# A change to a kernel

A Trainium2 kernel in raw Bass. Each change is traced through the code before it is run; then its result is given, and at the end why.

## The inputs

From the reference program:

~~~python
D_MODEL = 1024
BATCH = 1
SEQ = 512
DEPTH = 2
CHUNK = 64
N_EVEN = (DEPTH + 1) // 2
N_ODD = DEPTH // 2
LRU_WIDTH = 512
LRU_BLOCKS = 8
LRU_BLOCK = LRU_WIDTH // LRU_BLOCKS
LRU_CONV = 4
LRU_C = 8.0
SB_HEADS = 8
SB_HEAD_DIM = 64
SB_WIDTH = SB_HEADS * SB_HEAD_DIM
SB_QBLOCK = 128
EVEN_IN = 2 * LRU_WIDTH + 3 * SB_WIDTH
EVEN_MIX = LRU_WIDTH + SB_WIDTH
SW_HEADS = 16
SW_KV_HEADS = 4
SW_GROUPS = SW_HEADS // SW_KV_HEADS
SW_HEAD_DIM = 64
SW_WINDOW = 128
SW_WINDOW_CHUNKS = SW_WINDOW // CHUNK
ODD_IN = (SW_HEADS + 2 * SW_KV_HEADS) * SW_HEAD_DIM
ROPE_THETA = 10000.0
D_FF = 2816
FFN_CONV = 3
RMS_EPS = 1e-6
kernel_name = "hybrid_rglru_stickbreak_swa_convffn"
~~~

The reference program's inputs, by name, type and shape:

~~~text
x: float32 [1, 512, 1024]
positions: int32 [1, 512]
even_w_in: float32 [1, 1024, 2560]
even_conv_w: float32 [1, 4, 512]
even_conv_b: float32 [1, 512]
lru_w_a: float32 [1, 8, 64, 64]
lru_b_a: float32 [1, 8, 64]
lru_w_x: float32 [1, 8, 64, 64]
lru_b_x: float32 [1, 8, 64]
lru_lambda: float32 [1, 512]
even_w_out: float32 [1, 1024, 1024]
odd_w_qkv: float32 [1, 1024, 1536]
odd_sinks: float32 [1, 16]
odd_w_o: float32 [1, 1024, 1024]
ffn_w_up: float32 [2, 1024, 5632]
ffn_conv_w: float32 [2, 3, 5632]
ffn_conv_b: float32 [2, 5632]
ffn_w_down: float32 [2, 2816, 1024]
norm_mix_pre: float32 [2, 1024]
norm_mix_post: float32 [2, 1024]
norm_ffn_pre: float32 [2, 1024]
norm_ffn_post: float32 [2, 1024]
~~~

## The kernel

This version passes the check below. Parts that the changes do not touch are left out, as marked.

~~~python
from contextlib import ExitStack
import numpy as np
import concourse.bass as bass
from concourse import mybir
F32 = mybir.dt.float32
F32R = mybir.dt.float32r
BF16 = mybir.dt.bfloat16
I32 = mybir.dt.int32
ALU = mybir.AluOpType
ACT = mybir.ActivationFunctionType
AX = mybir.AxisListType
P = 128
T = 512
D = 1024
DT = D // P
TT = T // P
LRU = 512
LT = LRU // P
HD = 64
SB_HEADS = 8
F = 2816
FT = F // P
CHUNK = 64
NCH = T // CHUNK
KV = 4
# ... lines 26 to 28 left out
RING = 3
UK = 8
DOWN_K = [(0, 8), (8, 16), (16, FT)]
N_IN, N_OUT, N_UP, N_DOWN, N_QKV = 10, 4, FT, 4 * len(DOWN_K), 6
# ... lines 33 to 47 left out
def group_of(u):
    shift = 0
    for layer in range(2):
        if u >= U_DOWN[layer] + N_DOWN:
            shift += G_SHIFT
        elif u >= U_DOWN[layer]:
            return U_DOWN[layer] - shift + (u - U_DOWN[layer]) // len(DOWN_K)
    return u - shift
# ... lines 56 to 59 left out
    for layer in range(2):
# ... lines 61 to 65 left out
def build(nc, io, out):
    es = ExitStack()
    sem_names = {}
    def sem(name):
        sem_names[name] = es.enter_context(nc.semaphore(name))
        return sem_names[name]
    base = (nc.sbuf_base + 31) // 32 * 32
    where = [base]
    def at(name, shape, dt, offset):
        return nc.alloc_sbuf_tensor_at(name, shape, dt, offset=offset)
# ... lines 76 to 98 left out
    ones_r = place("ones_r", [P, P], F32R)
# ... lines 100 to 115 left out
    tmp0 = where[0]
# ... lines 117 to 120 left out
    big0 = where[0]
# ... lines 122 to 128 left out
    def inbig(name, shape, dt):
        t = at(name, shape, dt, big.at_)
        big.at_ += size(shape, dt)
        assert big.at_ <= where[0], name
        return t
# ... lines 134 to 136 left out
    ang = inbig("ang", [P, T], F32)
    turns = inbig("turns", [P, T], F32)
    angc = inbig("angc", [P, T], F32)
    start_end = big.at_
    gate_w = at("gate_w", [P, 2, LT, P], F32, start_end)
    big.at_ = big0
    y_hi = inbig("y_hi", [P, DT, T], F32R)
    y_lo = inbig("y_lo", [P, DT, T], F32R)
    mix0 = big.at_
    assert start_end + 2 * LT * P * 4 <= mix0
    lru_a = at("lru_a", [P, LT, T], F32, big0 + LT * T * 4)
    lru_th = at("lru_th", [P, LT, T], F32, big0 + (DT + LT) * T * 4)
    qT = inbig("qT", [P, LT, T], F32)
    kT = inbig("kT", [P, LT, T], F32)
    v0 = inbig("v0", [P, TT, LRU], F32)
    att0 = big.at_
    xc = inbig("xc", [P, LT, T], F32)
    gr = inbig("gr", [P, LT, T], F32)
    lru_r = inbig("lru_r", [P, LT, T], F32)
    lru_i = inbig("lru_i", [P, LT, T], F32)
    big.at_ = att0
    SPAN = sum(T - P * j for j in range(TT))
    OFF = [0, T, 2 * T, T + (T - P)]
    z_s = [inbig(f"z_s{b}", [P, SPAN], F32) for b in range(4)]
    sp_lo = [at(f"sp_lo{b}", [P, SPAN], F32R, big.at_ + b * SPAN * 4) for b in range(2)]
    sp = [inbig(f"sp{b}", [P, SPAN], F32) for b in range(2)]
    assert sumsq_at + 2 * SPAN * 4 <= big0
# ... lines 164 to 170 stand in the diff
    rsw = [[inbig(f"rsw0{b}", [P, T], F32) for b in range(2)]]
    rp.append([at(f"rp1{b}", [P, T], F32, big.at_ + b * T * 4) for b in range(2)])
    rsw.append([at(f"rsw1{b}", [P, T], F32, big.at_ + (2 + b) * T * 4) for b in range(2)])
    prob = [inbig(f"prob{b}", [P, 8, P], F32) for b in range(2)]
    probT = [inbig(f"probT{b}", [P, 8, P], F32) for b in range(2)]
    m_tok = at("m_tok", [P, TT, D], F32, m_at)
    x_tok = at("x_tok", [P, TT, D], F32, m_at + TT * D * 4)
    last_gain = at("last_gain", [P, D], F32, tables_at)
    ps = es.enter_context(nc.psum_tensor("ps", [P, 8 * T], F32))
    def bank(b, n=1):
        return ps[:, T * b:T * (b + n)]
    def group_banks(g):
        return 6 if g == N_IN - 1 else 2 * (g % 3)
    const_in, vec_in, pos_in, gates_in, sink_in = (sem(n) for n in (
        "const_in", "vec_in", "pos_in", "gates_in", "sink_in"))
    x_loaded = [sem(f"x_loaded{q}") for q in range(4)]
    first_in = [sem(f"first_in{n}") for n in range(8)]
    first_hi, first_lo, pregain_in = sem("first_hi"), sem("first_lo"), sem("pregain_in")
    w_loaded = [sem(f"w_loaded{s}") for s in range(RING)]
    w_hi_done, w_lo_done, unit_done, group_evac = (sem(n) for n in (
        "w_hi_done", "w_lo_done", "unit_done", "group_evac"))
    zeroed, consts_cast, vec_mm, vec_done, xt_mm, xt_copied = (sem(n) for n in (
        "zeroed", "consts_cast", "vec_mm", "vec_done", "xt_mm", "xt_copied"))
    hx_hi_done, hx_ready, post_t, x_new, m_first = (sem(n) for n in (
        "hx_hi_done", "hx_ready", "post_t", "x_new", "m_first"))
    sq_done, sum_done, ms_mm, std_done, rcol_done, diag_done, bc_mm, rbc_done = (sem(n) for n in (
        "sq_done", "sum_done", "ms_mm", "std_done", "rcol_done", "diag_done", "bc_mm", "rbc_done"))
    setup_v, setup_a = sem("setup_v"), sem("setup_a")
    xc_center, xc_tap, gate_mm, gate_act, lru_act, lru_dve = (sem(n) for n in (
        "xc_center", "xc_tap", "gate_mm", "gate_act", "lru_act", "lru_dve"))
    y_hi_done, y_ready = sem("y_hi_done"), sem("y_ready")
    z_mm, z_copied, abs_done, exp_done, ln_done, sp_done, sp_hi_done, sp_lo_done = (sem(n) for n in (
        "z_mm", "z_copied", "abs_done", "exp_done", "ln_done", "sp_done", "sp_hi_done", "sp_lo_done"))
    cum_mm, t_done, w_done, av_mm = (sem(n) for n in ("cum_mm", "t_done", "w_done", "av_mm"))
    scaled, center, tapped, gelu_done, prod_done, g_hi_done, g_ready = (sem(n) for n in (
        "scaled", "center", "tapped", "gelu_done", "prod_done", "g_hi_done", "g_ready"))
# ... lines 207 to 213 stand in the diff
        "last_gain_in", "xtok_mm", "xtok_copied", "mtok_mm", "mtok_sq", "mtok_done"))
    tok_sum, tok_std, tok_rms, out_done, stored = (sem(n) for n in ("tok_sum", "tok_std", "tok_rms", "out_done", "stored"))
    PHASES = [U_IN, U_OUT[0], U_UP[0], U_DOWN[0], U_QKV, U_OUT[1], U_UP[1], U_DOWN[1]]
    FFN_TAPS = V_ROWS0
    def ffn_vec(layer, what, j):
        return FFN_TAPS + V_ROWSF * layer + 2 * FT * what + j
    def gain(which, layer, i):
        c = 16 * which + 8 * layer + i
        return vec[:, c:c + 1]
# ... lines 223 to 231 left out
    def first_piece(n):
        return n % 2, slice(2 * (n // 2), 2 * (n // 2) + 2)
# ... lines 234 to 240 left out
    def swap_halves(queue, i, b):
        queue.wait_ge(rope_raw, 2 * i + b + 1)
# ... lines 243 to 246 left out
    def _(sp_):
        def slot_free(u, i=None, per=0):
            if i is not None:
                sp_.wait_ge(unit_done, i * per + (u - RING + 1))
            elif u >= RING:
                sp_.wait_ge(unit_done, u - RING + 1)
        def load(u, src, dst=None):
            s = u % RING
            sp_.dma_start(w_raw[s][:] if dst is None else dst, src).then_inc(w_loaded[s], 16)
# ... lines 256 to 265 left out
        sp_.dma_start(const[:], io["consts"]).then_inc(const_in, 16)
        xv = io["x"][0].rearrange("(t p) d -> p t d", p=P)
        for q in range(4):
            sp_.dma_start(x_in[:, :, 256 * q:256 * q + 256], xv[:, :, 256 * q:256 * q + 256]).then_inc(x_loaded[q], 16)
            if q == 0:
                sp_.dma_start(vrow[0:16, 0, :], io["norm_mix_pre"].rearrange("l (i c) -> (l i) c", c=P)).then_inc(pregain_in, 16)
# ... lines 272 to 282 left out
        for src, n in rows:
            sp_.dma_start(vrow[row:row + n, 0, :], src).then_inc(vec_in, 16)
            row += n
        for layer in range(2):
# ... lines 287 to 289 left out
            sp_.dma_start(vrow[0:2 * n, 1 + 2 * layer, :], wv[0:2 * n]).then_inc(vec_in, 16)
            sp_.dma_start(vrow[0:n, 2 + 2 * layer, :], wv[2 * n:3 * n]).then_inc(vec_in, 16)
            sp_.dma_start(vrow[n:2 * n, 2 + 2 * layer, :], bv).then_inc(vec_in, 16)
        load_cols(2, w_in, order[2])
        sp_.dma_start(pos_i[:], io["positions"][0:1, :].broadcast_to([P, T])).then_inc(pos_in, 16)
        sp_.dma_start(sink_row[:], io["odd_sinks"][0:1, :].broadcast_to([P, 16])).then_inc(sink_in, 16)
        sp_.wait_ge(zeroed, 1)
        for g, name in enumerate(("lru_w_a", "lru_w_x")):
            wv = io[name][0].rearrange("(i a) c d -> a c i d", a=2)
            for a in range(2):
                sp_.dma_start(gate_w[64 * a:64 * a + 64, g, :, 64 * a:64 * a + 64], wv[a]).then_inc(gates_in, 16)
        for u in range(3, N_IN):
            load_cols(u, w_in, order[u])
        for layer in range(2):
            if layer == 1:
                for j, c0 in enumerate((D, 0, 256)):
                    load_cols(U_QKV + j, w_qkv, c0)
                def swap(i):
                    swap_halves(sp_, i, 0)
                load_cols(U_QKV + 3, w_qkv, 512)
                load_cols(U_QKV + 4, w_qkv, 768)
                swap(0)
                swap(1)
                load_cols(U_QKV + 5, w_qkv, D + KV * HD)
# ... lines 314 to 321 stand in the diff
                sp_.wait_ge(v_raw, 4)
                sp_.dma_start(v1s[0:64, 1:TT, :], v1[64:128, 0:TT - 1, :]).then_inc(v_shift, 16)
                sp_.dma_start(v1s[64:128, 1:TT, :], v1[0:64, 1:TT, :]).then_inc(v_shift, 16)
            w_o = (io["even_w_out"], io["odd_w_o"])[layer][0]
            for j in range(2 * layer, N_OUT):
                load_cols(U_OUT[layer] + j, w_o, 256 * j)
            if layer == 1:
                sp_.dma_start(last_gain[:], io["norm_ffn_post"][1:2, :].broadcast_to([P, D])).then_inc(last_gain_in, 16)
# ... lines 330 to 336 left out
            with sp_.Fori(0, 6) as i:
# ... lines 338 to 342 left out
            with sp_.Fori(0, 4) as i:
                for c, (k0, k1) in enumerate(DOWN_K):
                    u = U_DOWN[layer] + c
                    slot_free(u, i, RING)
                    src = w_down[k0 * P:k1 * P, bass.ds(i * 256, 256)].rearrange("(k p) n -> p k n", p=P)
                    load(u, src, whole(u % RING, k1 - k0))
        for t in range(TT):
            for h in range(2):
                half = slice(h * D // 2, (h + 1) * D // 2)
                sp_.wait_ge(out_done, 2 * t + h + 1)
                sp_.dma_start(out[0, P * t:P * t + P, half], m_tok[:, t, half]).then_inc(stored, 16)
        sp_.wait_ge(stored, 16 * 2 * TT)
    @block.gpsimd
# ... lines 356 to 361 stand in the diff
                    if n:
                        pool.wait_ge(ms_mm, n)
                    ins = pool.tensor_tensor(sumsq[:], sq[0][:], sq[1][:], ALU.add)
                else:
                    pool.wait_ge(sum_done, N_SUMS * n + i - 1)
                    ins = pool.tensor_tensor(sumsq[:], sumsq[:], sq[i % 2][:], ALU.add)
                ins.then_inc(sum_done, 1)
    @block.scalar
    def _(act):
        def split_hi(u, k=UK, i=None, per=RING, cnt=0):
            s = u % RING
            at_ = loaded_at(u)
            act.wait_ge(w_loaded[s], at_ if i is None else i * cnt + at_)
            act.activation(w_hi[s][:, 0:k], w_raw[s][:, 0:k], ACT.Copy).then_inc(w_hi_done, 1)
# ... lines 376 to 381 left out
        def root(n):
            act.wait_ge(ms_mm, n + 1)
            act.activation(std[:], bank(7)[:, 0:TT], ACT.Sqrt, scale=1.0 / D, bias=eps).then_inc(std_done, 1)
        eps = narrow[:, 9, 0:1]
        def first_split_hi(n):
            u, ks = first_piece(n)
            act.wait_ge(first_in[n], 16)
            act.activation(w_hi[u][:, ks], w_raw[u][:, ks], ACT.Copy).then_inc(piece_signal(n, first_hi, w_hi_done), 1)
        for i in range(DT):
# ... lines 391 to 393 left out
            act.activation(hx_hi[:, i, :], x[:, i, :], ACT.Identity, scale=gain(0, 0, i)).then_inc(hx_hi_done, 1)
# ... lines 395 to 419 left out
        def sb_out(ti):
            act.wait_ge(av_mm, 2 * ti + 2)
            act.activation(y_hi[:, LT + ti, :], bank(6 + ti % 2), ACT.Copy).then_inc(y_hi_done, 1)
        def sb_hi(h):
            act.wait_ge(sp_done, h + 1)
            act.activation(sp_hi[h % 2][:], sp[h % 2][:], ACT.Copy).then_inc(sp_hi_done, 1)
        act.wait_ge(vec_done, 2)
        for u in range(N_IN):
# ... lines 428 to 436 left out
            if 2 <= u < 6:
                t = u - 2
                for b, (dst, bias) in enumerate(((lru_r, V_BA), (lru_i, V_BX))):
                    act.wait_ge(gate_mm, 2 * t + b + 1)
                    act.activation(dst[:, t, :], bank(6 + b), ACT.Sigmoid, bias=col(bias + t)).then_inc(gate_act, 1)
# ... lines 442 to 455 left out
            if u == 7:
                act.wait_ge(lru_dve, 4 + LT + 1)
                act.activation(y_hi[:, 0:LT, :], lru_r[:], ACT.Copy).then_inc(y_hi_done, 1)
# ... lines 459 to 462 left out
        for h in range(SB_HEADS):
# ... lines 464 to 470 left out
            if h == 2:
                split_hi(U_OUT[0] + 2)
        sb_out(SB_HEADS // 2 - 1)
        def boundary(bi, n, which, layer, u):
            root(n)
            for i in range(DT):
                act.wait_ge(x_new, DT * bi + i + 1)
                act.activation(hx_hi[:, i, :], x[:, i, :], ACT.Identity, scale=gain(which, layer, i)).then_inc(hx_hi_done, 1)
                square(n + 1, i, x[:, i, :])
            split_hi(u + 2)
            root(n + 1)
        def out_projection(layer, n):
            for j in range(N_OUT):
                u = U_OUT[layer] + j
# ... lines 485 to 493 stand in the diff
                act.wait_ge(m_first, 4 * (n // 2) + mp + 1)
            else:
                act.wait_ge(unit_done, u + 1)
            square(n, 2 * mp + b, bank(group_banks(group_of(u)) + b))
        def ffn_up(layer, j, u, i=None):
            f = FT * layer + j
            g = group_of(u)
# ... lines 501 to 509 left out
            if v is not None:
                split_hi(v, i=i, cnt=32)
# ... lines 512 to 514 left out
            act.activation(tile_(g_hi, j), cv[:], ACT.Copy).then_inc(g_hi_done, 1)
        def token_squares(u, mp, b):
            if b == 0:
                act.wait_ge(mtok_mm, mp + 1)
                if mp:
                    act.wait_ge(mtok_sq, TT * mp)
            else:
                act.wait_ge(unit_done, u + 1)
            for t in (2 * b, 2 * b + 1):
                c0 = T * group_banks(group_of(u)) + 256 * t
                act.activation(sq[b][:, 256 * (t % 2):256 * (t % 2) + 256], ps[:, c0:c0 + 256], ACT.Square, accum_out=narrow[:, t, mp:mp + 1]).then_inc(mtok_sq, 1)
        def ffn(layer):
            for j in range(3):
                ffn_up(layer, j, U_UP[layer] + j)
            with act.Fori(0, 5) as i:
                for j in range(RING):
                    ffn_up(layer, i * RING + (3 + j), U_UP[layer] + 3 + j, i)
            for j in range(18, FT):
                ffn_up(layer, j, U_UP[layer] + j)
# ... lines 534 to 558 stand in the diff
        boundary(1, 3, 0, 1, U_QKV)
        swap_halves(act, 0, 1)
        split_hi(U_QKV + 3)
        swap_halves(act, 1, 1)
        for k in range(2, N_QKV - 1):
            split_hi(U_QKV + k + 2)
            swap_halves(act, k, 1)
        for c in range(NCH + 2):
            if c < NCH:
                kw = HD if c == 0 else P
# ... lines 569 to 572 left out
                bk = bank(sw_banks(c), 2).rearrange("p (e k) -> p e k", k=P)
                for e in range(8):
                    act.activation(prob[c % 2][:, e, 0:kw], bk[:, e, 0:kw], ACT.Exp, bias=narrow[:, o, e:e + 1],
                                   accum_out=narrow[:, o + 1, e:e + 1]).then_inc(p_done, 1)
                act.activation(narrow[:, o + 2, 0:8], narrow[:, o + 3, 0:8], ACT.Exp).then_inc(ex_done, 1)
            if c == 0:
                act.wait_ge(unit_done, U_QKV + N_QKV)
                for t in range(TT):
                    c0 = T * group_banks(group_of(U_QKV + N_QKV - 1)) + 256 * t
                    act.activation(v1[:, t, :], ps[:, c0:c0 + 256], ACT.Identity, scale=rcol[:, t:t + 1]).then_inc(v_raw, 1)
            if c < 2:
                split_hi(U_OUT[1] + 1 + c)
            if 1 <= c <= NCH:
                d = c - 1
                kw = HD if d == 0 else P
                for q in range(2):
# ... lines 589 to 591 left out
                    act.activation(probT[d % 2][0:kw, 4 * q:4 * q + 4, :], bank(4 + q).rearrange("p (e k) -> p e k", k=P)[0:kw],
                                   ACT.Copy).then_inc(pt_copied, 1)
            if c >= 2:
                d = c - 2
                act.wait_ge(o_mm, d + 1)
                act.activation(y_hi[:, :, CHUNK * d:CHUNK * d + CHUNK],
                               bank(6 + d % 2).rearrange("p (k t) -> p k t", t=CHUNK), ACT.Copy).then_inc(y_hi_done, 1)
# ... lines 599 to 605 left out
    def _(dve):
        def split_lo(u, k=UK, i=None):
            s = u % RING
            dve.wait_ge(w_hi_done, u + 1 if i is None else i * RING + (u + 1))
            dve.tensor_tensor(w_lo[s][:, 0:k], w_raw[s][:, 0:k], w_hi[s][:, 0:k], ALU.subtract).then_inc(w_lo_done, 1)
# ... lines 611 to 619 left out
        def spread(n):
            dve.wait_ge(bc_mm, n + 1)
            dve.tensor_copy(rbc[:], bank(6)).then_inc(rbc_done, 1)
# ... lines 623 to 633 left out
        dve.tensor_copy(vec[:, 0:16], bank(5)[:, 0:16]).then_inc(vec_done, 1)
        dve.wait_ge(vec_done, 1)
        for i in range(DT):
            dve.wait_ge(xt_mm, i + 1)
            dve.tensor_copy(x[:, i, :], bank(6 + i % 2)).then_inc(xt_copied, 1)
# ... lines 639 to 645 left out
        dve.tensor_copy(vec[:, 16:V_ROWS0 + 2 * V_ROWSF], bank(5)[:, 16:V_ROWS0 + 2 * V_ROWSF]).then_inc(vec_done, 1)
# ... lines 647 to 652 left out
        chain = sem("setup_chain")
# ... lines 654 to 697 left out
        def lru_inputs():
# ... lines 699 to 703 left out
            dve.scalar_tensor_tensor(out=lru_r[:], in0=lru_r[:], scalar=1.0, in1=lru_th[:], op0=ALU.add, op1=ALU.mult).then_inc(lru_dve, 1)
        def lru_scan():
# ... lines 706 to 708 left out
            for t in range(LT):
                dve.tensor_tensor_scan(out=xc[:, t, :], data0=lru_a[:, t, :], data1=lru_i[:, t, :], initial=0.0,
                                       op0=ALU.mult, op1=ALU.add).then_inc(lru_dve, 1)
# ... lines 712 to 714 left out
        def sb_z(h):
# ... lines 716 to 718 left out
            dve.tensor_copy(z_s[h % 4][:], bank(0, 3)[:, 0:SPAN]).then_inc(z_copied, 1)
        def sb_t(h):
            dve.wait_ge(cum_mm, h + 1)
            dve.tensor_tensor(z_s[h % 4][:], z_s[h % 4][:], bank(3, 3)[:, 0:SPAN], ALU.subtract).then_inc(t_done, 1)
        def sb_out(ti):
            dve.wait_ge(y_hi_done, 1 + ti + 1)
            dve.tensor_tensor(y_lo[:, LT + ti, :], bank(6 + ti % 2), y_hi[:, LT + ti, :], ALU.subtract).then_inc(y_ready, 1)
        def sb_softplus(h):
            dve.wait_ge(ln_done, h + 1)
            dve.scalar_tensor_tensor(out=sp[h % 2][:], in0=z_s[h % 4][:], scalar=0.0, in1=sp[h % 2][:], op0=ALU.max, op1=ALU.add).then_inc(sp_done, 1)
# ... lines 729 to 731 left out
        for u in range(N_IN):
# ... lines 733 to 737 left out
            if u < 2:
# ... lines 739 to 743 left out
                for s in range(1, 4):
                    for b in range(2):
# ... lines 746 to 750 left out
                        dve.scalar_tensor_tensor(out=xc[:, t, s:], in0=(ug, uv)[b][:, 0:T - s], scalar=col(V_CONV + 4 * (3 - s) + t),
                                                 in1=xc[:, t, s:], op0=ALU.mult, op1=ALU.add).then_inc(xc_tap, 1)
            elif u < 8:
                dst = {1: gr, 2: qT, 3: kT}[u // 2]
# ... lines 755 to 786 left out
        for h in range(SB_HEADS):
# ... lines 788 to 796 left out
            if h == 2:
                split_lo(U_OUT[0] + 2)
        sb_out(SB_HEADS // 2 - 1)
        def m_copy(n, u, mp, pair):
            for b in range(2):
                dve.wait_ge(sq_done, DT * n + 2 * mp + b + 1)
                ins = dve.tensor_copy(m[:, 2 * mp + b, :], bank(pair + b))
            ins.then_inc(group_evac, 1)
# ... lines 805 to 830 stand in the diff
            dve.wait_ge(rbc_done, (n + 1) // 2 + 1)
        def ffn_up(layer, j, u, i=None):
            f = FT * layer + j
            g = group_of(u)
            b0 = group_banks(g)
# ... lines 836 to 838 left out
            dve.tensor_tensor(ug[:], bank(b0), rbc[:], ALU.mult).then_inc(scaled, 1)
            dve.tensor_tensor(uv[:], bank(b0 + 1), rbc[:], ALU.mult).then_inc(group_evac, 1)
            for s in (1, 2):
                for b, (src, dst) in enumerate(((ug, cg), (uv, cv))):
# ... lines 843 to 846 left out
                    dve.scalar_tensor_tensor(out=dst[:, s:], in0=src[:, 0:T - s], scalar=col(ffn_vec(layer, 2 - s, j + FT * b)),
                                             in1=dst[:, s:], op0=ALU.mult, op1=ALU.add).then_inc(tapped, 1)
            v = split_at(layer, u)
            if v is not None:
                split_lo(v, i=i)
# ... lines 852 to 856 left out
        def token_gains(u, mp, b):
            if mp == b == 0:
                dve.wait_ge(last_gain_in, 16)
            dve.wait_ge(mtok_sq, TT * mp + 2 * b + 2)
            ts = slice(2 * b, 2 * b + 2)
            if mp == 3:
                dve.tensor_reduce(narrow[:, ts, 4], narrow[:, ts, 0:4], AX.X, ALU.add).then_inc(tok_sum, 1)
            g = last_gain[:, 256 * mp:256 * mp + 256].unsqueeze(1).broadcast_to([P, 2, 256])
            dve.tensor_tensor(m_tok[:, ts, 256 * mp:256 * mp + 256], bank(group_banks(group_of(u)) + b).rearrange("p (t c) -> p t c", t=2),
                              g, ALU.mult).then_inc(mtok_done, 1)
            if mp < 3:
                return
            dve.wait_ge(tok_std, b + 1)
            dve.reciprocal(rcol[:, ts], std[:, ts]).then_inc(tok_rms, 1)
            dve.wait_ge(tok_rms, b + 1)
            dve.wait_ge(mtok_done, 2 * mp + b + 1)
            dve.wait_ge(xtok_copied, DT)
            for t in (2 * b, 2 * b + 1):
                for h in range(2):
                    half = slice(h * D // 2, (h + 1) * D // 2)
                    dve.scalar_tensor_tensor(out=m_tok[:, t, half], in0=m_tok[:, t, half], scalar=rcol[:, t:t + 1],
                                             in1=x_tok[:, t, half], op0=ALU.mult, op1=ALU.add).then_inc(out_done, 1)
        def ffn(layer):
            for j in range(3):
                ffn_up(layer, j, U_UP[layer] + j)
            with dve.Fori(0, 5) as i:
                for j in range(RING):
                    ffn_up(layer, i * RING + (3 + j), U_UP[layer] + 3 + j, i)
            for j in range(18, FT):
                ffn_up(layer, j, U_UP[layer] + j)
# ... lines 887 to 903 stand in the diff
        boundary(1, 3, (3, 0), (0, 1), U_QKV)
        def raw(i):
            u = U_QKV + i
            b0 = group_banks(group_of(u))
            dve.wait_ge(unit_done, u + 1)
            if i >= 2:
                dve.wait_ge(rope_done, 2 * i)
            for b in range(2):
                if i == 0:
                    ins = dve.tensor_tensor(rp[0][b][:], bank(b0 + b), rbc[:], ALU.mult)
                else:
                    ins = dve.scalar_tensor_tensor(out=rp[i % 2][b][:], in0=bank(b0 + b), scalar=SCALE, in1=rbc[:], op0=ALU.mult, op1=ALU.mult)
                ins.then_inc(rope_raw, 1)
        def rope_finish(i):
            r, sw = rp[i % 2], rsw[i % 2]
            for b in range(2):
                dve.wait_ge(rope_sw[i % 2][b], 64 * (i // 2 + 1))
                dve.tensor_tensor(r[b][:], r[b][:], cos_t[:], ALU.mult).then_inc(rope_mul, 1)
                dve.tensor_tensor(sw[b][:], sw[b][:], sin_t[:], ALU.mult).then_inc(rope_mul, 1)
            for b in range(2):
                dve.wait_ge(rope_mul, 4 * i + 2 * b + 2)
# ... lines 925 to 931 stand in the diff
        raw(0)
        raw(1)
        split_lo(U_QKV + 3)
        rope_finish(0)
        raw(2)
        split_lo(U_QKV + 4)
        rope_finish(1)
        split_lo(U_QKV + 5)
        raw(3)
        rope_finish(2)
        raw(4)
# ... lines 943 to 951 stand in the diff
            dve.wait_ge(s_mm, c + 1)
            bk = bank(sw_banks(c), 2).rearrange("p (e k) -> p e k", k=P)
            if c >= 2:
                dve.wait_ge(ex_done, c - 1)
            dve.tensor_reduce(narrow[:, o, 0:8], bk[:, :, 0:kw], AX.X, ALU.max).then_inc(smax_done, 1)
            dve.wait_ge(smax_done, c + 1)
            dve.tensor_tensor(narrow[:, o, 0:8], narrow[:, o, 0:8], sink[:], ALU.max).then_inc(sw_step, 1)
            dve.wait_ge(sw_step, max_steps(c) + 1)
            dve.tensor_tensor(narrow[:, o + 3, 0:8], sink[:], narrow[:, o, 0:8], ALU.subtract).then_inc(sw_step, 1)
            dve.tensor_scalar(narrow[:, o, 0:8], narrow[:, o, 0:8], -1.0, None, ALU.mult).then_inc(negm_done, 1)
        def sw_norm(c):
            kw = HD if c == 0 else P
            o = 4 * (c % 2)
            dve.wait_ge(ex_done, c + 1)
            dve.tensor_tensor(narrow[:, o + 1, 0:8], narrow[:, o + 1, 0:8], narrow[:, o + 2, 0:8], ALU.add).then_inc(sw_step, 1)
# ... lines 967 to 969 left out
            pr = prob[c % 2][:, :, 0:kw]
            dve.tensor_tensor(pr, pr, narrow[:, o + 1, 0:8].unsqueeze(2).broadcast_to([P, 8, kw]), ALU.mult).then_inc(pn_done, 1)
        def sw_lo(c):
            dve.wait_ge(y_hi_done, 1 + LT + c + 1)
            ys = slice(CHUNK * c, CHUNK * c + CHUNK)
            dve.tensor_tensor(y_lo[:, :, ys], bank(6 + c % 2).rearrange("p (k t) -> p k t", t=CHUNK), y_hi[:, :, ys], ALU.subtract).then_inc(y_ready, 1)
# ... lines 976 to 986 stand in the diff
                split_lo(U_OUT[1] + 1 + c)
        sw_lo(NCH - 2)
        sw_lo(NCH - 1)
        out_projection(1, 5)
# ... lines 991 to 993 left out
    def _(pe):
        def three(dst, s_hi, s_lo, r_hi, r_lo, first, last):
            pe.matmul(dst, s_hi, r_hi, start=first, stop=False)
            pe.matmul(dst, s_hi, r_lo, start=False, stop=False)
            return pe.matmul(dst, s_lo, r_hi, start=False, stop=last)
        def unit_ready(u, i=None):
            pe.wait_ge(w_lo_done, u + 1 if i is None else i * RING + (u + 1))
        def banks_free(g, i=None):
            if i is not None:
                pe.wait_ge(group_evac, i * RING + evacuated(g - 3))
            elif g >= 3:
                q = g - 3 - G_QKV
                if 0 <= q < N_QKV - 1:
                    pe.wait_ge(rope_raw, 2 * q + 2)
# ... lines 1008 to 1014 left out
        def columns(u, ks, src, b0, k_first=0, k_last=UK - 1, koff=0, signal_first=False):
            for b in range(2):
                for k in ks:
                    last = three(bank(b0 + b), *weights(u, k, b), src[0][:, k + koff, :], src[1][:, k + koff, :],
                                 k + koff == k_first, k + koff == k_last)
                if signal_first and b == 0:
                    last.then_inc(m_first, 1)
            return last
        def tokens(u, b0, fill=None):
            s = u % RING
            for t in range(TT):
                dst = ps[:, T * b0 + 256 * t:T * b0 + 256 * t + 256]
                tt = slice(P * t, P * t + P)
                if fill is not None:
                    fill(t)
                for k in range(UK):
                    r = [w[s][:, k].rearrange("p b n -> p (b n)") for w in (w_hi, w_lo)]
                    last = three(dst, hx_hi[:, k, tt], hx_lo[:, k, tt], r[0], r[1], k == 0, k == UK - 1)
            return last
# ... lines 1034 to 1036 left out
        def mean_square(n):
            if n:
                pe.wait_ge(std_done, n)
            for src, (ready, value) in ((sumsq, (sum_done, N_SUMS * (n + 1))), (sq[0], (sq_done, DT * n + DT - 1)),
                                        (sq[1], (sq_done, DT * (n + 1)))):
                pe.wait_ge(ready, value)
# ... lines 1043 to 1048 stand in the diff
        def first_two(u, ready, fill=None):
            for j in range(2):
                banks_free(group_of(u + j))
                if u:
                    unit_ready(u + j)
            for k in range(UK):
# ... lines 1055 to 1057 left out
                for j in range(2):
                    b0 = group_banks(group_of(u + j))
                    src = y if u in U_OUT else hx
                    last = None
                    for b in range(2):
                        last = three(bank(b0 + b), *weights(u + j, k, b), src[0][:, k, :], src[1][:, k, :], k == 0, k == UK - 1)
                        if u in U_OUT and k == UK - 1 and b == 0:
                            last.then_inc(m_first, 1)
                    if k == UK - 1:
                        last.then_inc(unit_done, 1)
        def unit(u, src, i=None):
            g = group_of(u)
            banks_free(g, i)
            unit_ready(u, i)
            columns(u, range(UK), src, group_banks(g), signal_first=src is y).then_inc(unit_done, 1)
        pe.wait_ge(const_in, 16)
        pe.wait_ge(pregain_in, 16)
        pe.transpose(bank(5)[:, 0:16], vrow[0:16, 0, :], ident[0:16, 0:16]).then_inc(vec_mm, 1)
        def turn(i):
# ... lines 1077 to 1079 left out
            for t in range(TT):
                last = pe.transpose(bank(6 + i % 2)[:, P * t:P * t + P], x_in[:, t, P * i:P * i + P], ident)
            last.then_inc(xt_mm, 1)
        def turn_vectors():
# ... lines 1084 to 1086 left out
            for r, n in enumerate([V_ROWS0] + [4 * FT] * 4):
                last = pe.transpose(bank(5)[:, c:c + n], vrow[0:n, r, :], ident[0:n, 0:n])
                c += n
            last.then_inc(vec_mm, 1)
        turn(0)
        turn(1)
        def fill_start(k):
# ... lines 1094 to 1097 left out
            if k == DT - 1:
                pe.wait_ge(xt_copied, DT)
# ... lines 1100 to 1109 left out
        for u in range(2, N_IN):
            if u < 8:
                unit(u, hx)
            elif u == 8:
                banks_free(group_of(u))
                unit_ready(u)
                tokens(u, group_banks(group_of(u))).then_inc(unit_done, 1)
            if 2 <= u < 6:
# ... lines 1118 to 1122 left out
                for b in range(2):
                    if t:
                        pe.wait_ge(gate_act, 2 * t - 1 + b)
                    pe.matmul(bank(6 + b), gate_w[:, b, t, :], xc[:, t, :], start=True, stop=True).then_inc(gate_mm, 1)
        def sb_z(h):
            hh = slice(HD * (h % 2), HD * (h % 2) + HD)
            if h:
                pe.wait_ge(z_copied, h)
            for j in range(TT):
                dst = ps[:, OFF[j]:OFF[j] + T - P * j]
                pe.matmul(dst, kT[hh, h // 2, P * j:P * j + P], qT[hh, h // 2, P * j:T], start=True, stop=False)
                last = pe.matmul(dst[:, 0:P], ident_b[:], mask_b[:], start=False, stop=True)
            last.then_inc(z_mm, 1)
        def sb_cum(h):
# ... lines 1137 to 1139 left out
            for j in range(TT):
                for jj in range(j, TT):
                    n = T - P * jj
                    dst = ps[:, 3 * T + OFF[j] + P * (jj - j):3 * T + OFF[j] + P * (jj - j) + n]
                    for part in (sp_hi[h % 2], sp_lo[h % 2]):
                        last = pe.matmul(dst, (tri_r if jj == j else ones_r)[:], part[:, OFF[jj]:OFF[jj] + n],
                                         start=(jj == j and part is sp_hi[h % 2]), stop=(jj == TT - 1 and part is not sp_hi[h % 2]))
            last.then_inc(cum_mm, 1)
        def sb_av(h):
            ti, hh = h // 2, h % 2
            pe.wait_ge(w_done, h + 1)
            if ti >= 2 and hh == 0:
                pe.wait_ge(y_ready, 1 + ti - 1)
            for j in range(TT):
                n = T - P * j
                last = pe.matmul(bank(6 + ti % 2)[HD * hh:HD * hh + HD, P * j:T], v0[:, j, HD * h:HD * h + HD],
                                 z_s[h % 4][:, OFF[j]:OFF[j] + n], start=(j == 0), stop=(j == TT - 1))
            last.then_inc(av_mm, 1)
# ... lines 1158 to 1163 left out
        tokens(u, group_banks(group_of(u)), fill=lambda t: sb_z(1) if t == 2 else None).then_inc(unit_done, 1)
        pe.wait_ge(group_evac, N_IN)
        for h in range(SB_HEADS):
            sb_cum(h)
            if h + 2 < SB_HEADS:
                sb_z(h + 2)
            if h:
                sb_av(h - 1)
# ... lines 1172 to 1178 stand in the diff
        def out_projection(layer):
            first_two(U_OUT[layer], (lambda k: pe.wait_ge(y_ready, 1 if k < LT else k - LT + 2)) if layer == 0 else
                      (lambda k: pe.wait_ge(y_ready, 1 + LT + NCH)))
            for j in range(2, N_OUT):
                unit(U_OUT[layer] + j, y)
        def ffn(layer, bi):
            u0 = U_UP[layer]
            n = 4 * layer + 1
            boundary(n, bi, u0)
# ... lines 1188 to 1194 left out
            g_up = group_of(U_DOWN[layer])
            for mp in range(4):
                b0 = group_banks(g_up + mp)
                if layer == 0 or mp < 3:
                    banks_free(g_up + mp)
                else:
                    pe.wait_ge(mtok_done, 2)
                for c, (k0, k1) in enumerate(DOWN_K):
                    u = U_DOWN[layer] + 3 * mp + c
                    unit_ready(u)
                    pe.wait_ge(g_ready, FT * layer + k1)
                    if layer == 0:
                        columns(u, range(k1 - k0), gg, b0, k_last=FT - 1, koff=k0, signal_first=c == 2).then_inc(unit_done, 1)
                        continue
                    for t in range(TT):
                        dst = ps[:, T * b0 + 256 * t:T * b0 + 256 * t + 256]
                        tt = slice(P * t, P * t + P)
                        for k in range(k0, k1):
                            r = [w[u % RING][:, k - k0].rearrange("p b n -> p (b n)") for w in (w_hi, w_lo)]
                            last = three(dst, g_hi[:, k, tt], g_lo[:, k, tt], r[0], r[1], k == 0 and t % 2 == 0, k == FT - 1 and t % 2 == 1)
                        if c == 2 and t == 1:
                            last.then_inc(mtok_mm, 1)
                    last.then_inc(unit_done, 1)
                    if mp < 2 and c < 2:
                        for i in range(4 * mp + 2 * c, 4 * mp + 2 * c + 2):
                            if i >= 2:
                                pe.wait_ge(xtok_copied, i - 1)
                            for t in range(TT):
                                last = pe.transpose(bank(6 + i % 2)[:, P * t:P * t + P], x[:, i, P * t:P * t + P], ident)
                            last.then_inc(xtok_mm, 1)
# ... lines 1225 to 1229 left out
            if k < N_QKV - 1:
                unit(u, hx)
        def sw_scores(c):
            if c >= 2:
                pe.wait_ge(ex_done, c - 1)
# ... lines 1235 to 1243 stand in the diff
            pe.wait_ge(pn_done, c + 1)
            if c:
                pe.wait_ge(pt_copied, 2 * c)
            for e in range(8):
                last = pe.transpose(ps[0:kw, T * 4 + P * e:T * 4 + P * e + P], prob[c % 2][:, e, 0:kw], ident)
                if e % 4 == 3:
                    last.then_inc(pt_mm, 1)
        def sw_values(c):
            pe.wait_ge(pt_copied, 2 * (c + 1))
            if c >= 2:
                pe.wait_ge(y_ready, 1 + LT + c - 1)
            if c == 2:
                pe.wait_ge(v_shift, 32)
            kw = HD if c == 0 else P
            v = v1[0:HD, 0] if c == 0 else (v1[:, (c - 1) // 2] if c % 2 else v1s[:, c // 2])
            for e in range(8):
                kv, h = e % KV, e // KV
                dst = bank(6 + c % 2)[HD * h:HD * h + HD, P * kv:P * kv + P]
# ... lines 1262 to 1267 stand in the diff
        u = U_QKV + N_QKV - 1
        banks_free(group_of(u))
        unit_ready(u)
        tokens(u, group_banks(group_of(u)), fill=lambda t: first_scores() if t == TT - 1 else None).then_inc(unit_done, 1)
        pe.wait_ge(v_raw, TT)
# ... lines 1273 to 1282 stand in the diff
    es.close()
_INS = ["x", "positions", "even_w_in", "even_conv_w", "even_conv_b", "lru_w_a", "lru_b_a", "lru_w_x", "lru_b_x",
        "lru_lambda", "even_w_out", "odd_w_qkv", "odd_sinks", "odd_w_o", "ffn_w_up", "ffn_conv_w", "ffn_conv_b",
        "ffn_w_down", "norm_mix_pre", "norm_mix_post", "norm_ffn_pre", "norm_ffn_post"]
def _consts():
# ... lines 1288 to 1293 left out
    half = HD // 2
    c[:, 4 * P] = (10000.0 ** (-np.arange(half) / half)).astype(np.float32)[np.arange(P) % half]
    c[:, 4 * P + 1] = np.where(np.arange(P) % HD < half, -1.0, 1.0)
# ... lines 1297 to 1310 left out
~~~

## The check

Each version is built for the chip and then run in the instruction-level simulator with its race detector on. The run must end, and the outputs must be finite and agree with the reference within bounds. A version can fail by a data race, a semaphore race, a deadlock, NaN or inf, wrong values, a read of memory that it has not written, or a refusal by the build. The simulator fills memory that was never written with NaN and refuses most reads of bytes that still belong to an earlier tile. The race detector takes semaphore waits and drains, with what follows from them, as order. Queue order serves between TensorE's matmuls and transposes, except in the row-tile case below; on another engine it does not order a compute instruction's write after an earlier compute instruction's read, whatever the distance. It also counts as data races, when nothing orders them, two engines on one PSUM bank and 32-partition quadrant, reads included; two matmuls from different row tiles of one tiling mode into one bank and quadrant; and two Pool instructions in which different Q7 cores both read or both write the same 16 partitions, the cores being counted from each operand's start partition. A wait on an engine's compute instruction covers its earlier compute instructions. Most reads of SBUF or PSUM bytes last written under another tensor's name are refused, padding included.

## Change 1, to the kernel above

~~~diff
--- before.py
+++ after.py
@@ -164,7 +164,8 @@
     sp_hi = [at(f"sp_hi{b}", [P, SPAN], F32R, sumsq_at + b * SPAN * 4) for b in range(2)]
     big.at_ = mix0
     qr = inbig("qr", [P, KV, NCH, 2, CHUNK], F32)
-    kr = inbig("kr", [P, KV, T], F32)
+    kz = [inbig("kz0", [P, KV, T], F32), at("kz1", [P, KV, T], F32, tmp0)]
+    assert tmp0 + KV * T * 4 <= big0
     v1 = inbig("v1", [P, TT, KV * HD], F32)
     v1s = inbig("v1s", [P, TT, KV * HD], F32)
     rp = [[inbig(f"rp0{b}", [P, T], F32) for b in range(2)]]
@@ -207,7 +208,7 @@
     rope_sw = [[sem(f"rope_swapped{i}{b}") for b in range(2)] for i in range(2)]
     rope_raw, rope_mul, rope_done, v_shift, v_raw = (sem(n) for n in (
         "rope_raw", "rope_mul", "rope_done", "v_shift", "v_raw"))
-    k_copied = sem("k_copied")
+    k_copied, kz_zeroed = sem("k_copied"), sem("kz_zeroed")
     s_mm, smax_done, negm_done, p_done, ex_done, sw_step, pn_done, pt_mm, pt_copied, o_mm = (sem(n) for n in (
         "s_mm", "smax_done", "negm_done", "p_done", "ex_done", "sw_step", "pn_done", "pt_mm", "pt_copied", "o_mm"))
     last_gain_in, xtok_mm, xtok_copied, mtok_mm, mtok_sq, mtok_done = (sem(n) for n in (
@@ -314,8 +315,8 @@
                 swap(2)
                 sp_.wait_ge(rope_done, 4)
                 for kv in range(KV):
-                    a, b = 64 * (kv % 2), 64 * (1 - kv % 2)
-                    sp_.dma_start(kr[b:b + 64, kv, :], kr[a:a + 64, kv, :]).then_inc(k_copied, 16)
+                    a, b = kv % 2, 1 - kv % 2
+                    sp_.dma_start(kz[b][HD * b:HD * b + HD, kv, :], kz[a][HD * a:HD * a + HD, kv, :]).then_inc(k_copied, 16)
                 for i in range(3, 5):
                     load_cols(U_OUT[layer] + i - 3, io["odd_w_o"][0], 256 * (i - 3))
                     swap(i)
@@ -356,6 +357,10 @@
     def _(pool):
         pool.memset(gate_w[:], 0.0).then_inc(zeroed, 1)
         for n in range(7):
+            if n == 5:
+                pool.wait_ge(rope_raw, 2)
+                for a in range(2):
+                    pool.memset(kz[a][HD * (1 - a):HD * (1 - a) + HD], 0.0).then_inc(kz_zeroed, 1)
             for i in range(1, N_SUMS + 1):
                 pool.wait_ge(sq_done, DT * n + i + 1)
                 if i == 1:
@@ -485,9 +490,10 @@
                 split = j > 0
                 if j == N_OUT - 1:
                     act.preload_act_table_set("sqrt_and_others")
+                    split_hi(u + 2)
                 for b in range(2):
                     m_squares(n, u, j, b)
-                if split:
+                if split and j < N_OUT - 1:
                     split_hi(u + 2)
         def m_squares(n, u, mp, b):
             if b == 0:
@@ -534,25 +540,25 @@
             for mp in range(4):
                 for c in range(3):
                     u = U_DOWN[layer] + 3 * mp + c
-                    if c == 2 and mp == 3:
-                        act.preload_act_table_set("sqrt_and_others")
-                    if c == 2 and layer == 0:
-                        for b in range(2):
-                            m_squares(4 * layer + 3, u, mp, b)
-                    if layer == 1 and mp < 2 and c < 2:
-                        for i in range(4 * mp + 2 * c, 4 * mp + 2 * c + 2):
-                            act.wait_ge(xtok_mm, i + 1)
-                            act.activation(x_tok[:, :, P * i:P * i + P], bank(6 + i % 2).rearrange("p (t c) -> p t c", c=P),
-                                           ACT.Copy).then_inc(xtok_copied, 1)
-                    if c == 2 and layer == 1:
-                        for b in range(2):
-                            token_squares(u, mp, b)
                     v = u + 2
                     if v < U_DOWN[layer] + N_DOWN:
                         k0, k1 = DOWN_K[(3 * mp + c + 2) % 3]
                         split_hi(v, k1 - k0)
                     elif v < N_UNITS:
                         split_hi(v)
+                    if c == 2 and mp == 3:
+                        act.preload_act_table_set("sqrt_and_others")
+                    if c == 2:
+                        for b in range(2):
+                            if layer == 0:
+                                m_squares(3, u, mp, b)
+                            else:
+                                token_squares(u, mp, b)
+                    if layer == 1 and mp < 2 and c < 2:
+                        for i in range(4 * mp + 2 * c, 4 * mp + 2 * c + 2):
+                            act.wait_ge(xtok_mm, i + 1)
+                            act.activation(x_tok[:, :, P * i:P * i + P], bank(6 + i % 2).rearrange("p (t c) -> p t c", c=P),
+                                           ACT.Copy).then_inc(xtok_copied, 1)
         out_projection(0, 1)
         boundary(0, 1, 2, 0, U_UP[0])
         ffn(0)
@@ -805,26 +811,32 @@
         def out_projection(layer, n):
             for j in range(N_OUT):
                 u = U_OUT[layer] + j
+                if j == N_OUT - 1:
+                    split_lo(u + 2)
                 m_copy(n, u, j, group_banks(group_of(u)))
-                if j > 0:
+                if 0 < j < N_OUT - 1:
                     split_lo(u + 2)
-        def residual(bi, n, which, layer, i):
-            dve.scalar_tensor_tensor(out=m[:, i, :], in0=m[:, i, :], scalar=gain(which, layer, i), in1=bank(6),
-                                     op0=ALU.mult, op1=ALU.mult).then_inc(post_t, 1)
-            dve.wait_ge(post_t, DT * bi + i + 1)
-            dve.tensor_tensor(x[:, i, :], x[:, i, :], m[:, i, :], ALU.add).then_inc(x_new, 1)
         def boundary(bi, n, post, pre, u):
             inverse_rms(n)
             dve.wait_ge(bc_mm, n + 1)
+            def normed(i):
+                dve.scalar_tensor_tensor(out=m[:, i, :], in0=m[:, i, :], scalar=gain(*post, i), in1=bank(6),
+                                         op0=ALU.mult, op1=ALU.mult).then_inc(post_t, 1)
+            def add(i):
+                dve.wait_ge(post_t, DT * bi + i + 1)
+                dve.tensor_tensor(x[:, i, :], x[:, i, :], m[:, i, :], ALU.add).then_inc(x_new, 1)
             def lo(i):
                 dve.wait_ge(hx_hi_done, DT * (bi + 1) + i + 1)
                 dve.scalar_tensor_tensor(out=hx_lo[:, i, :], in0=x[:, i, :], scalar=gain(*pre, i), in1=hx_hi[:, i, :],
                                          op0=ALU.mult, op1=ALU.subtract).then_inc(hx_ready, 1)
+            normed(0)
+            add(0)
             for i in range(DT):
-                residual(bi, n, *post, i)
-                if i:
-                    lo(i - 1)
-            lo(DT - 1)
+                if i + 1 < DT:
+                    normed(i + 1)
+                lo(i)
+                if i + 1 < DT:
+                    add(i + 1)
             split_lo(u + 2)
             inverse_rms(n + 1)
             spread(n + 1)
@@ -887,17 +899,17 @@
             for mp in range(4):
                 for c in range(3):
                     u = U_DOWN[layer] + 3 * mp + c
-                    if c == 2 and layer == 0:
-                        m_copy(4 * layer + 3, u, mp, group_banks(group_of(u)))
-                    if c == 2 and layer == 1:
-                        for b in range(2):
-                            token_gains(u, mp, b)
                     v = u + 2
                     if v < U_DOWN[layer] + N_DOWN:
                         k0, k1 = DOWN_K[(3 * mp + c + 2) % 3]
                         split_lo(v, k1 - k0)
                     elif v < N_UNITS:
                         split_lo(v)
+                    if c == 2 and layer == 0:
+                        m_copy(3, u, mp, group_banks(group_of(u)))
+                    if c == 2 and layer == 1:
+                        for b in range(2):
+                            token_gains(u, mp, b)
         out_projection(0, 1)
         boundary(0, 1, (1, 0), (2, 0), U_UP[0])
         ffn(0)
@@ -925,7 +937,7 @@
                 if i == 0:
                     for h in range(2):
                         hh = slice(HD * h, HD * h + HD)
-                        dve.tensor_tensor(kr[hh, 2 * b + h, :], r[b][hh, :], sw[b][hh, :], ALU.add).then_inc(rope_done, 1)
+                        dve.tensor_tensor(kz[h][hh, 2 * b + h, :], r[b][hh, :], sw[b][hh, :], ALU.add).then_inc(rope_done, 1)
                 else:
                     chunks = [t[b][:].rearrange("p (c t) -> p c t", t=CHUNK) for t in (r, sw)]
                     dve.tensor_tensor(qr[:, i - 1, :, b, :], chunks[0], chunks[1], ALU.add).then_inc(rope_done, 1)
@@ -943,9 +955,9 @@
         rope_finish(3)
         rope_finish(4)
         def max_steps(c):
-            return 2 * c + 2 * max(c - 1, 0)
+            return 4 * c
         def norm_steps(c):
-            return 2 * min(c + 2, NCH) + 2 * c
+            return 4 * c + 2
         def sw_max(c):
             kw = HD if c == 0 else P
             o = 4 * (c % 2)
@@ -976,11 +988,9 @@
         sw_max(0)
         split_lo(U_OUT[1])
         for c in range(NCH):
-            if c == 0:
-                sw_max(1)
             sw_norm(c)
-            if c + 2 < NCH:
-                sw_max(c + 2)
+            if c + 1 < NCH:
+                sw_max(c + 1)
             if c >= 2:
                 sw_lo(c - 2)
             if c < 2:
@@ -1043,6 +1053,9 @@
                 for t in range(TT):
                     last = pe.matmul(bank(7)[:, t:t + 1], src[:, P * t:P * t + P], ones[:, 0:1], start=src is sumsq and t == 0, stop=src is sq[1] and t == TT - 1)
             last.then_inc(ms_mm, 1)
+        def keep_clock(n):
+            for _ in range(n):
+                pe.matmul(bank(7)[:, P:2 * P], ones_r[:], ones_r[:], start=True, stop=True)
         def spread(n):
             pe.wait_ge(diag_done, n + 1)
             pe.matmul(bank(6), ones, diag[:].rearrange("p t c -> p (t c)"), start=True, stop=True).then_inc(bc_mm, 1)
@@ -1172,7 +1185,9 @@
         sb_av(SB_HEADS - 1)
         def boundary(n, bi, u):
             mean_square(n)
+            keep_clock(16)
             spread(n)
+            keep_clock(36)
             first_two(u, lambda k: pe.wait_ge(hx_ready, DT * (bi + 1) + k + 1),
                       fill=lambda k: mean_square(n + 1) if k == DT - 1 else None)
             spread(n + 1)
@@ -1235,9 +1250,9 @@
             kw = HD if c == 0 else P
             k0 = 0 if c == 0 else CHUNK * (c - 1)
             for e in range(8):
-                kv, hh = e % KV, slice(HD * (e // KV), HD * (e // KV) + HD)
+                kv, h = e % KV, e // KV
                 dst = ps[:, T * sw_banks(c) + P * e:T * sw_banks(c) + P * e + kw]
-                last = pe.matmul(dst, qr[hh, kv, c].rearrange("p g t -> p (g t)"), kr[hh, kv, k0:k0 + kw], start=True, stop=True)
+                last = pe.matmul(dst, qr[:, kv, c].rearrange("p g t -> p (g t)"), kz[h][:, kv, k0:k0 + kw], start=True, stop=True)
             last.then_inc(s_mm, 1)
         def sw_turn(c):
             kw = HD if c == 0 else P
@@ -1262,6 +1277,7 @@
                 last = pe.matmul(dst, v[:, HD * kv:HD * kv + HD], probT[c % 2][0:kw, e, :], start=True, stop=True)
             last.then_inc(o_mm, 1)
         def first_scores():
+            pe.wait_ge(kz_zeroed, 2)
             pe.wait_ge(k_copied, 64)
             pe.wait_ge(rope_done, 12)
             sw_scores(0)
@@ -1273,10 +1289,10 @@
         sw_scores(1)
         for c in range(NCH):
             sw_turn(c)
+            if c:
+                sw_values(c - 1)
             if c + 2 < NCH:
                 sw_scores(c + 2)
-            if c:
-                sw_values(c - 1)
         sw_values(NCH - 1)
         out_projection(1)
         ffn(1, 2)
~~~

### Trace

1. The diff, hunk by hunk.
- SBUF: `kr` becomes `kz0` (in the big area) and `kz1` at `tmp0`, each [128, 4, 512] F32, 8192 B per partition.
- Semaphore `kz_zeroed` is added.
- SP: the four K half copies now go between `kz[a]` and `kz[b]`, on `k_copied`.
- Pool: at n == 5, a wait on `rope_raw` and two memsets of the unused halves of `kz`.
- ACT `out_projection`: for j == 3, `split_hi(u + 2)` moves ahead of the squares.
- ACT down projection: `split_hi` moves ahead of the squares, and the x_tok copies move last.
- DVE `out_projection`: the split moves ahead of `m_copy` at j == 3.
- DVE `boundary`: `residual` is divided into `normed` and `add`, and interleaved with `lo`.
- DVE down projection: the split moves ahead of `m_copy` and `token_gains`.
- DVE `rope_finish`: K goes into `kz[h][hh, ...]`.
- DVE attention: `max_steps`, `norm_steps` and the order of `sw_max` change.
- PE: `keep_clock(n)` is new, matmuls of `ones_r` into `bank(7)[:, 128:256]`.
- PE `boundary`: 16 of them before `spread(n)`, 36 after it.
- PE `sw_scores`: a full 128-row contraction on `kz[h]`. `first_scores` also waits on `kz_zeroed`. `sw_values(c - 1)` moves ahead of `sw_scores(c + 2)`.

2. Zeroing of `kz`. The memsets cover partitions 64..127 of `kz0` and 0..63 of `kz1`. RoPE writes h = 0 to `kz0[0:64, 2b]` and h = 1 to `kz1[64:128, 2b+1]`. The SP copies: kv = 0 takes `kz0[0:64, 0]` to `kz1[64:128, 0]`, and kv = 1 takes `kz1[64:128, 1]` to `kz0[0:64, 1]`. So `kz0[0:64]` and `kz1[64:128]` receive all four heads, and the other halves are zeros. The product with all 128 rows of `qr` equals the old half product. `rope_done >= 4` precedes the copies, and `pe.wait_ge(kz_zeroed, 2)` with `k_copied, 64` closes the reads.

3. Could `kz1` at `tmp0` overwrite live temporaries? Pool waits `rope_raw >= 2`, which DVE raises in `raw(0)`, after `boundary(1, ...)` and hence after layer 0's feed-forward. The names placed at `tmp0` are left out, so the overlap itself cannot be finished. The printed assertion `tmp0 + KV * T * 4 <= big0` bounds the extent. No failure can be shown from these lines.

4. Does Pool stall at n = 5? Sums n = 3 and 4 serve `boundary(1, 3, ...)` and are issued before the wait. `raw(0)` needs only those. No cycle.

5. ACT `out_projection(0)`, j = 3: u = U_OUT[0] + 3, and `split_hi(u + 2)` waits `w_loaded`. SP loads unit u + 2 after `unit_done >= u`, which means units through u - 1 are complete. PE's unit u does not need the squares of j = 3, so the early split cannot wait on itself. DVE's `split_lo(u + 2)` needs only that `w_hi_done`. The count of `w_hi_done` keeps its order.

6. Down projection: v = u + 2, loaded after unit u - 1 completes. For layer 1, mp = 0, c = 0, ACT splits v and then waits `xtok_mm`; PE issues those transposes after unit u, whose split came two units earlier. At c = 2, `token_squares` waits `mtok_mm`, which unit u raises. PE's `pe.wait_ge(xtok_copied, i - 1)` refers to copies whose own splits precede them. Nothing circular is found.

7. DVE `boundary`: `normed(0)`, `add(0)`, `normed(1)`, `lo(0)`, `add(1)`, and so on to `lo(7)`. `post_t` for `add(i)` is 8·bi + i + 1, and exactly i + 1 of them precede it. `lo(0)` waits `hx_hi_done` of tile 0, for which ACT needs `x_new` of tile 0, raised by `add(0)`. The last trip is `lo(7)` after `add(7)`. Both counts hold.

8. Step counts: the order is max(0), norm(0), max(1), norm(1), and so on. Each `sw_max` adds two to `sw_step`, and `sw_norm` two more, as the old formula 2·min(c+2, 8) + 2c also counts. Before max(c) stand 4c, and before norm(c) 4c + 2. Trip c = 3: 12 and 14. Last: 28 and 30. The new constants agree.

9. PE attention order: at c = 1, `sw_turn(1)`, `sw_values(0)`, `sw_scores(3)`. DVE's `sw_max(2)` needs `s_mm >= 3`, from scores(2), issued in trip 0. `sw_values(0)` waits `pt_copied >= 2`, already demanded by `sw_turn(1)`. A middle trip, c = 4: `sw_values(3)` waits `y_ready >= 1 + LT + 2`, that is `sw_lo(1)`, which DVE issues in its trip 3 after `sw_max(4)`; scores(4) was issued in PE trip 2. It progresses.

10. `keep_clock` operands: `ones_r` is F32R in SBUF, [128, 128] on both sides, and 128 fp32 outputs fit in one bank. `sb_cum` on the same queue already used `ones_r`, so it has been written. Legal.

11. What does bank 7 hold when the first 16 run? In `boundary(1, 0, ...)`, `mean_square(1)` writes `bank(7)[:, t:t + 1]` and ends with `last.then_inc(ms_mm, 1)`. ACT's `root(1)` does `act.wait_ge(ms_mm, n + 1)`, that is 2, and then `act.activation(std[:], bank(7)[:, 0:TT], ACT.Sqrt, ...)`. That increment releases ACT's read.

12. Immediately after it, PE issues `keep_clock(16)`: 16 writes to `bank(7)[:, 128:256]`, all partitions, with no wait. Does something make PE stop for the Sqrt? In `mean_square(n)` the `std_done` wait is `pe.wait_ge(std_done, n)`, which is 1: the previous root, not this one. The wait following this root is `pe.wait_ge(diag_done, n + 1)` inside `spread(n)`, after the 16 matmuls. Nothing orders ACT's read against them.

13. The columns differ (0..3 against 128..255), but bank and quadrants are the same. The Trainium skill's PSUM page says that a TensorE write and a ScalarE read in one bank × quadrant collide even at disjoint columns, and says to guard by bank. The check counts this as a data race. The same pair recurs at n = 3 and n = 5. The data in columns 0..3 would survive, since `start=True` clears bits and not bytes, so this is a conflict of access and not of values.

14. The later 36: they follow `spread(n)`, whose `diag_done` wait follows the root's std, so ACT's read is over. `root(n + 1)` reads only after `mean_square(n + 1)`, behind them in PE order. `first_two` in these boundaries uses banks 0..5. These are ordered.

15. Weighing: the reorderings trace clean where printed. The unresolved `tmp0` overlap belongs to layer 1. The unordered pair in steps 11 to 13 arises at the first boundary after the layer 0 output projection, on every schedule, because no wait separates the two. The forecast is a data race on PSUM bank 7 between the clock-keeping matmuls and ScalarE's Sqrt read.

Verdict before the run: it fails with a data race (chance of passing: 4 in 100).

### Result

The version failed with a data race.

~~~text
PsumBankConflict: PSUM bank conflict (core 0): Activation READ(ps) and the earlier PE WRITE(ps) both use PSUM bank 7, partitions 0-31, and nothing orders them: the earlier instruction is PE instruction #1111 and engine Activation is only synchronized with PE instructions through #1095.
Prior Instruction I-4574 :  PE Matmult out=[dt.float32@ps_set+3712:[[4096, 128], [1, 128]]] in=[dt.float32r@ones_r_64_set:[[128, 128], [1, 128]], dt.float32r@ones_r_64_set:[[128, 128], [1, 128]]] start_tensor_calc=True stop_tensor_calc=True tile_size=(128, 128) tile_position=(0, 0) 
Current Instruction I-827 : ACT Activation wait:S[ms_mm]>=2 out=[dt.float32@std_71_set:[[4, 128], [1, 4]]] in=[dt.float32@ps_set+3584:[[4096, 128], [1, 4]], dt.float32@narrow_70_set+72:[[80, 128], [1, 1]], 0.0009765625, 0] func=ActivationFunctionType.Sqrt  update:S[std_done]++1
~~~

## Trying a fix

Steps 11 to 13 found it: I-827 is the Sqrt in `root(1)`, released by `ms_mm` at 2, and PE #1111, I-4574, is a `keep_clock(16)` matmul, beyond the synchronized #1095. The first burst needs a bank without a reader: 6, until `spread(n)`. This keeps it under the Sqrt.

~~~diff
--- before.py
+++ after.py
@@ -1054,7 +1054,7 @@
                     last = pe.matmul(bank(7)[:, t:t + 1], src[:, P * t:P * t + P], ones[:, 0:1], start=src is sumsq and t == 0, stop=src is sq[1] and t == TT - 1)
             last.then_inc(ms_mm, 1)
-        def keep_clock(n):
+        def keep_clock(n, b):
             for _ in range(n):
-                pe.matmul(bank(7)[:, P:2 * P], ones_r[:], ones_r[:], start=True, stop=True)
+                pe.matmul(bank(b)[:, P:2 * P], ones_r[:], ones_r[:], start=True, stop=True)
         def spread(n):
             pe.wait_ge(diag_done, n + 1)
@@ -1186,7 +1186,7 @@
         def boundary(n, bi, u):
             mean_square(n)
-            keep_clock(16)
+            keep_clock(16, 6)
             spread(n)
-            keep_clock(36)
+            keep_clock(36, 7)
             first_two(u, lambda k: pe.wait_ge(hx_ready, DT * (bi + 1) + k + 1),
                       fill=lambda k: mean_square(n + 1) if k == DT - 1 else None)
~~~

Bank 6's earlier readers are behind PE: the `y_ready` waits cover attention at n = 1 and 5, and the `group_evac` waits in the feed-forward cover DVE's `rbc` copy at n = 3. `spread(n)` then overwrites the whole bank in queue order. The 36 stay in bank 7, since DVE reads bank 6 there and `diag_done` follows the Sqrt. No count or space changes. The left-out names at `tmp0` remain the main risk. Chance of passing: 88 in 100.

The patched version passed the check.

The run confirms that the first burst has no conflict in bank 6; the patched version was not run on a chip. The patch cures the fault: the first 16 matmuls no longer share a bank with ScalarE's read, the later 36 stay in bank 7 and come after it, and no wait is added. All 52 matmuls of a boundary and the burst under the Sqrt are kept. The guess about the left-out names at `tmp0` raised no error in this run, and the check reported no other fault. The try's account of the order in banks 6 and 7 also rests on left-out lines, those of `inverse_rms` and part of `banks_free`.

## Why change 1 failed

The check and the Trainium skill's PSUM page give the rule: two engines on one bank and quadrant need an order, even at disjoint columns. Before the change PE came straight from `mean_square(n)` to the `diag_done` wait in `spread(n)`, and the next write to bank 7, in `mean_square(n + 1)`, stood behind a `std_done` wait.

A chip could meet the fault too, if the read and the matmuls overlap in time: the skill page reports `PSUM_COLLISION` with status 1004 for such pairs, and mostly wrong data for the colliding reader. This kernel was not run on a chip.

The trace in hindsight. Steps 11 to 13 decided it, with the right pair, the right `std_done` value of 1 and the right order.

Step 13 ends falsely: "this is a conflict of access and not of values". The bytes in columns 0..3 do stay in PSUM, but a colliding read can return wrong values, so `std` itself is at risk.

Step 14 holds: the patched version keeps the 36 matmuls in bank 7.

Step 3 rested on the left-out names at `tmp0`. Step 8 took the second `sw_step` of `sw_norm` from the old formula, since those lines are not printed. The patched version keeps both changes, so the simulator pass settles these doubts for the check only.

To carry over. When a PSUM access is added, such as a filler matmul, check that waits, direct or through other engines, order it before or after every access of another engine to the same bank and quadrant, reads included and even at other columns. An access to another bank needs no such order against them.
